# A change to a kernel

A Trainium2 kernel in raw Bass. Each change is traced through the code before it is run; then its result is given, and at the end why.

## The inputs

From the reference program:

~~~python
D_MODEL = 1024
BATCH = 1
SEQ = 512
DEPTH = 1
MLA_HEADS = 8
MLA_Q_LORA = 256
MLA_KV_LORA = 128
MLA_NOPE = 64
MLA_ROPE = 32
MLA_V = 64
MLA_QK = MLA_NOPE + MLA_ROPE
MLA_WIDTH = MLA_HEADS * MLA_V
ROPE_THETA = 10000.0
FOX_HEADS = 8
FOX_HEAD_DIM = 64
FOX_WIDTH = FOX_HEADS * FOX_HEAD_DIM
Q_BLOCK = 128
IN_SPLIT_SIZES = (MLA_Q_LORA, MLA_KV_LORA, MLA_ROPE, FOX_WIDTH, FOX_WIDTH, FOX_WIDTH, FOX_HEADS, D_MODEL, D_MODEL)
IN_COLS = MLA_Q_LORA + MLA_KV_LORA + MLA_ROPE + 3 * FOX_WIDTH + FOX_HEADS + 2 * D_MODEL
N_EXPERTS = 64
N_GROUPS = 8
TOPK_GROUPS = 4
TOP_K = 6
D_EXPERT = 256
D_SHARED = 256
ROUTED_SCALE = 2.5
EXPERT_BLOCK = 128
N_MOD = 6
NORM_EPS = 1e-6
NEG_INF = -1e30
HEAD_DIM = 64
H_NSA = 4
H_DIL = 6
H_SB = 6
DIL_PAIRS = ((128, 1), (512, 4), (2048, 16))
N_DIL_GROUPS = len(DIL_PAIRS)
H_PER_DIL = H_DIL // N_DIL_GROUPS
CMP_LEN = 32
CMP_STRIDE = 16
CMP_HIDDEN = 128
SEL_BLOCK = 64
SEL_TOPK = 16
WIN_NSA = 512
D_FF = 4 * D_MODEL
RMS_EPS = 1e-6
def setup_inputs(seed=0):
    out = dict(first_inputs(seed))
    for name, value in second_inputs(seed + 1).items():
        if name != "x":
            out[name + "_2"] = value
    return out
def setup_inputs(seed=0):
    import zlib
    import numpy as np
    out = dict(_drawn_inputs(seed))
    spreads = {}
    factors = {'g_mix_norm': 3.141,
     'g_q_lat': 8.0,
     'g_kv_lat': 6.682,
     'norm_mix_2': 4.624,
     'norm_mlp_2': 3.387,
     'qk_gain_nsa_2': 8.0,
     'qk_gain_dil_2': 8.0,
     'cmp_pe_2': 2.871}
    for name, (base, spread) in spreads.items():
        noise = np.random.default_rng([zlib.crc32(name.encode()), seed]).standard_normal(out[name].shape)
        drawn = base * np.exp(spread * noise) if base else spread * noise
        out[name] = jnp.asarray(drawn.astype(out[name].dtype))
    for name, factor in factors.items():
        out[name] = (out[name] * factor).astype(out[name].dtype)
    return out
~~~

## The kernel

This version passes the check below. Parts that the changes do not touch are left out, as marked.

~~~python
from contextlib import ExitStack, contextmanager
import concourse.bass as bass
from concourse import mybir
F32 = mybir.dt.float32
BF16 = mybir.dt.bfloat16
I32 = mybir.dt.int32
U32 = mybir.dt.uint32
ACT = mybir.ActivationFunctionType
ALU = mybir.AluOpType
AX = mybir.AxisListType
P = 128
S = 512
NT = S // P
D = 1024
# ... lines 15 to 18 left out
Q_LORA, KV_LORA, ROPE, NOPE, DH = 256, 128, 32, 64, 64
# ... lines 20 to 29 left out
H_NSA, H_DIL, H_SB = 4, 6, 6
# ... lines 31 to 37 left out
        self.eng, self.sem, self.base, self.n = eng, sem, 0, 0
# ... lines 39 to 44 left out
        self.nc, self.ctx, self.stage_sems = nc, ctx, []
# ... lines 46 to 55 left out
    def sb(self, name, shape, dt=F32, ctx=None):
        return (ctx or self.ctx).enter_context(self.nc.sbuf_tensor(name, shape, dt))
# ... lines 58 to 61 left out
def setup_stage(g, io):
    nc = g.nc
    with g.stage() as st:
# ... lines 65 to 80 left out
        def _(sp):
# ... lines 82 to 92 left out
            with sp.Fori(0, NS // 3 - 1) as i:
                for j in range(3):
                    sp.wait_ge(s_ps, 3 * i + j + 1)
                    sp.dma_start(w[:, j], wmod[:, :, bass.ds((3 * i + j + 3) * 512, 512)]).then_inc(s_w[j], 16)
# ... lines 97 to 101 left out
        def _(dve):
# ... lines 103 to 105 left out
            nc.vector.tensor_copy(g.identb[:], g.ident[:])
# ... lines 107 to 110 left out
            with dve.Fori(0, NS // 3) as i:
                for j in range(3):
                    dve.wait_ge(s_ps, 3 * i + j + 1)
                    m = g.mod[:, bass.ds((3 * i + j) * 512, 512)]
# ... lines 115 to 130 left out
def norm_stage(g, name, gain, hT, scale=None, shift=None, h_dram=None, out_x=None):
    nc = g.nc
    with g.stage() as st:
# ... lines 134 to 154 left out
        def _(act):
# ... lines 156 to 160 left out
            if not out_x:
                for t in range(NT):
                    act.wait_ge(s_t, 2 * t + 1)
                    nc.scalar.copy(hT[:, 0:4, t * P:t * P + P], g.ps[:, 2 * t, :].rearrange("p (k q) -> p k q", k=4))
# ... lines 165 to 186 left out
        if not out_x:
            @block.tensor
            def _(pe):
                for t in range(NT):
                    pe.wait_ge(s_h, t + 1)
                    for half in range(2):
                        for k in range(4):
                            c = (4 * half + k) * P
                            tr = nc.tensor.transpose(g.ps[:, 2 * t + half, k * P:k * P + P], h[:, t, c:c + P], g.ident[:])
                        tr.then_inc(s_t, 1)
def turn_stage(g, name, rows, width, cols, dram=None):
    nc = g.nc
    n = width // P
    with g.stage() as st:
# ... lines 201 to 213 left out
        def _(pe):
            for k in range(n):
                if k >= 8:
                    pe.wait_ge((s_act, s_dve)[k % 2], (k - 8) // 2 + 1)
                for t in range(NT):
                    tr = nc.tensor.transpose(g.ps[:, k % 8, t * P:t * P + P], rows[:, t, k * P:k * P + P], g.ident[:])
                tr.then_inc(s_t, 1)
        @block.scalar
        def _(act):
            for k in range(0, n, 2):
                act.wait_ge(s_t, k + 1)
                nc.scalar.copy(cols[:, k, :], g.ps[:, k % 8, :]).then_inc(s_act, 1)
# ... lines 226 to 230 left out
def project1_stage(g, io, hT, t1):
# ... lines 232 to 235 left out
    with g.stage() as st:
# ... lines 237 to 253 left out
        def evacuate(copy, s, t):
            src = g.ps[:, (s % 2) * 4 + t, :]
            if s == 0:
                return copy(t1["lat"][:, t, :], src[:, 0:416])
# ... lines 258 to 260 left out
            if s == 2:
                return copy(qk[:, 1, t, :], src)
            if s == 3:
                return copy(t1["v_fox"][:, t, :], src)
# ... lines 265 to 310 left out
        def _(act):
            for s in range(n):
                for t in range(NT):
                    if owner(s, t) == "act":
                        act.wait_ge(s_ps, 4 * s + t + 1)
                        evacuate(nc.scalar.copy, s, t).then_inc(s_act, 1)
# ... lines 317 to 327 left out
def latent_stage(g, io, t1):
    nc = g.nc
    lat, rope = t1["lat"], t1["rope"]
    with g.stage() as st:
# ... lines 332 to 372 left out
        def _(act):
# ... lines 374 to 380 left out
            nc.scalar.activation(fg[:, 1, :], fg[:, 0, :], ACT.Exp).then_inc(s_acts, 1)
            act.wait_ge(s_acts, 1)
            nc.scalar.activation(fg[:, 2, :], fg[:, 1, :], ACT.Ln, bias=1.0).then_inc(s_fl, 1)
# ... lines 384 to 429 left out
        def _(pe):
            pe.wait_ge(s_n, NT)
            for k in range(3):
                for t in range(NT):
                    tr = nc.tensor.transpose(g.ps[:, k, t * P:t * P + P], lat[:, t, k * P:k * P + P], g.ident[:])
                tr.then_inc(s_t, 1)
def up_stage(g, io, t1):
    nc = g.nc
    MLA_SCALE = 96 ** -0.5
    with g.stage() as st:
# ... lines 440 to 486 left out
                    mm = nc.tensor.matmul(g.ps[:, 4 + m, :], wt[:, k, h:h + 4, :], latT[:, k, :],
                                          start=k == 0, stop=k == 1)
                mm.then_inc(s_ps, 1)
            for m in range(4):
                pe.wait_ge(s_act, m + 1)
                nc.tensor.matmul(g.ps[:, m, :], wk[:, 2 * m:2 * m + 2, :], latT[:, 2, :],
                                 start=True, stop=True).then_inc(s_ps, 1)
            for t in range(NT):
                pe.wait_ge(s_rot, t // 2 + 1)
                nc.tensor.matmul(g.ps[:, 4 + t, :], latT[:, 2, t * P:t * P + P], wv[:],
                                 start=True, stop=True).then_inc(s_ps, 1)
        @block.scalar
        def _(act):
            for m in range(4):
                act.wait_ge(s_ps, m + 1)
                nc.scalar.mul(qn[:, m, :], g.ps[:, m, :], MLA_SCALE).then_inc(s_act, 1)
            for m in range(4):
                act.wait_ge(s_ps, 9 + m)
                nc.scalar.copy(kn[:, m, :], g.ps[:, m, :]).then_inc(s_act, 1)
        @block.vector
        def _(dve):
            link = Chain(dve, s_dst)
            for m in range(2):
                dve.wait_ge(s_ps, 4 + 2 * m + 2)
                link(nc.vector.scalar_tensor_tensor(qp[:, m, 0, :], g.ps[:, 4 + 2 * m, :], MLA_SCALE,
                                                    t1["rope"][:, 0, :], ALU.mult, ALU.mult))
                link(nc.vector.scalar_tensor_tensor(qp[:, m, 1, :], g.ps[:, 5 + 2 * m, :], MLA_SCALE,
                                                    t1["rope"][:, 1, :], ALU.mult, ALU.mult))
                nc.vector.tensor_tensor(qp[:, m, 0, :], qp[:, m, 0, :], qp[:, m, 1, :], ALU.add).then_inc(s_rot, 1)
            for t in range(NT):
                dve.wait_ge(s_ps, 13 + t)
                nc.vector.tensor_copy(t1["v_mla"][:, t, :], g.ps[:, 4 + t, :])
def at_least(eng, sem, base, value):
    if not isinstance(base, int) or base + value > 0:
        eng.wait_ge(sem, base + value)
def turns(eng, heads, body):
    n = heads // 2
    body(0, 0, False)
    if n > 1:
        with eng.Fori(1, n) as i:
            body(i, 8 * i, False)
    body(n, 8 * n, True)
def lagging(base, u, lag, drain):
    if (isinstance(base, int) and base == 0 and u < lag) or (drain and u >= lag):
        return None
    return (u - lag) % 8, u < lag
def fetch_heads(g, eng, heads, q, kk, q_parts, k_parts, s_qk, s_s):
    def fetch(head, j):
        for dst, parts in ((q, q_parts), (kk, k_parts)):
            r = 0
            for src, n, row in parts:
                eng.dma_start(dst[r:r + n, j, :], src[bass.ds(row(head), n), :]).then_inc(s_qk[j], 16)
                r += n
    fetch(0, 0)
    fetch(1, 1)
    with eng.Fori(1, heads // 2) as i:
        for j in range(2):
            eng.wait_ge(s_s, 8 * i - 4 + 4 * j)
            fetch(2 * i + j, j)
# ... lines 546 to 557 stand in the diff
        s_s = g.sem(name + "_scores_ready")
        s_m = g.sem(name + "_max_ready")
        s_p = g.sem(name + "_probs_ready")
        s_t = g.sem(name + "_turned")
        s_pt = g.sem(name + "_turned_copied")
        s_o = g.sem(name + "_values_ready")
        s_rl = g.sem(name + "_reciprocal_ready")
        s_od = g.sem(name + "_out_done")
        loads = 16 * (len(q_parts) + len(k_parts))
        block = st.enter_context(nc.Block())
        @block.sync
        def _(sp):
            fetch_heads(g, sp, heads, q, kk, q_parts, k_parts, s_qk, s_s)
        @block.tensor
        def _(pe):
            def body(i, base, drain):
                for u in range(8):
                    j, t = u // 4, u % 4
                    n = (t + 1) * P
                    if not drain:
                        if t == 0:
                            pe.wait_ge(s_qk[j], loads * i + loads)
                        at_least(pe, s_p, base, u - 2)
                        mk, first = mask(i, t)
                        nc.tensor.matmul(g.ps[:, u % 3, 0:n], q[:, j, t * P:t * P + P], kk[:, j, 0:n],
                                         start=True, stop=False)
                        nc.tensor.matmul(g.ps[:, u % 3, first:n], g.identb[:], mk,
                                         start=False, stop=True).then_inc(s_s, 1)
                    if (at := lagging(base, u, LT, drain)) is not None:
                        a = at[0]
                        at_least(pe, s_p, base, u - LT + 1)
                        at_least(pe, s_pt, base, u - LT - 1)
                        for b in range(a % 4 + 1):
                            tr = nc.tensor.transpose(g.ps[:, 3 + a % 2, b * P:b * P + P], p[:, a % 4, b * P:b * P + P],
                                                     g.ident[:])
                        tr.then_inc(s_t, 1)
                    if (at := lagging(base, u, LV, drain)) is not None:
                        a, head = at[0], 2 * i + at[0] // 4 - 2 * at[1]
# ... lines 596 to 602 stand in the diff
        @block.scalar
        def _(act):
            def body(i, base, drain):
                for u in range(8):
                    n = (u % 4 + 1) * P
                    if not drain:
                        at_least(act, s_t, base, u - 3)
                        at_least(act, s_m, base, u + 1)
                        col = bass.ds(8 * i + u, 1)
                        nc.scalar.activation(p[:, u % 4, 0:n], g.ps[:, u % 3, 0:n], ACT.Exp, bias=stats[:, 0, col],
                                             accum_out=stats[:, 1, col]).then_inc(s_p, 1)
# ... lines 614 to 621 stand in the diff
        @block.vector
        def _(dve):
            def body(i, base, drain):
                for u in range(8):
                    if not drain:
                        at_least(dve, s_s, base, u + 1)
                        nc.vector.tensor_reduce(stats[:, 0, bass.ds(8 * i + u, 1)], g.ps[:, u % 3, 0:(u % 4 + 1) * P],
                                                AX.X, ALU.max, negate=True).then_inc(s_m, 1)
                    if (at := lagging(base, u, LV, drain)) is not None:
                        a, head = at[0], 2 * i + at[0] // 4 - 2 * at[1]
                        at_least(dve, s_p, base, u - LV + 1)
                        nc.vector.reciprocal(rl[:, a:a + 1], stats[:, 1, bass.ds(8 * i + u - LV, 1)]).then_inc(s_rl, 1)
                        at_least(dve, s_rl, base, u - LV + 1)
                        at_least(dve, s_o, base, u - LV + 1)
                        nc.vector.tensor_scalar(out(a % 4, head), g.ps[:, 5 + a % 2, 0:DH], rl[:, a:a + 1], None,
                                                ALU.mult).then_inc(s_od, 1)
            turns(dve, heads, body)
def merge_stage(g, io, oT, gates, merged):
    nc = g.nc
    with g.stage() as st:
        w = g.sb("wo", [P, 2, 4, D], ctx=st)
        part = g.sb("merge_part", [P, 2, 2, 512], ctx=st)
        s_w = g.sem("wo_loaded")
        s_ps = g.sem("merge_ready")
        s_ev = g.sem("merge_evacuated")
        s_dve = g.sem("merge_dve_steps")
        block = st.enter_context(nc.Block())
        @block.sync
        def _(sp):
            for j, key in enumerate(("w_o_mla", "w_o_fox")):
                sp.dma_start(w[:, j], io[key][0].rearrange("(k p) n -> p k n", p=P)).then_inc(s_w, 16)
        @block.tensor
        def _(pe):
            pe.wait_ge(s_w, 32)
            for c in range(8):
                t, n = c // 2, c % 2
                if c >= 4:
                    pe.wait_ge(s_ev, c - 3)
                for j in range(2):
                    for k in range(4):
                        mm = nc.tensor.matmul(g.ps[:, 2 * (c % 4) + j, :], oT[:, 4 * j + k, t * P:t * P + P],
                                              w[:, j, k, n * 512:n * 512 + 512], start=k == 0, stop=k == 3)
                mm.then_inc(s_ps, 1)
        @block.vector
        def _(dve):
            link = Chain(dve, s_dve)
            for c in range(8):
                t, n = c // 2, c % 2
                dve.wait_ge(s_ps, c + 1)
                for j in range(2):
                    col = j * D + n * 512
                    ins = nc.vector.tensor_tensor(part[:, c % 2, j, :], g.ps[:, 2 * (c % 4) + j, :],
                                                  gates[:, t, col:col + 512], ALU.mult)
                    if j == 0:
                        link(ins)
                link(ins)
                nc.vector.tensor_tensor(merged[:, t, n * 512:n * 512 + 512], part[:, c % 2, 0, :], part[:, c % 2, 1, :],
                                        ALU.add).then_inc(s_ev, 1)
def add_product_stage(g, name, colsT, w_dram, kt, gate=None):
    nc = g.nc
    with g.stage() as st:
        w = g.sb(name + "_w", [P, kt, D], ctx=st)
        part = g.sb(name + "_part", [P, 8, 512], ctx=st)
        s_w = g.sem(name + "_w_loaded")
        s_ps = g.sem(name + "_ready")
        s_dve = g.sem(name + "_dve_steps")
        block = st.enter_context(nc.Block())
        @block.sync
        def _(sp):
            sp.dma_start(w[:], w_dram.rearrange("(k p) n -> p k n", p=P)).then_inc(s_w, 16)
        @block.tensor
        def _(pe):
            pe.wait_ge(s_w, 16)
            for c in range(8):
                t, n = c // 2, c % 2
                for k in range(kt):
# ... lines 698 to 721 left out
def block1_mixer(g, io, dbg):
    nc = g.nc
    with ExitStack() as a:
# ... lines 725 to 730 left out
        with ExitStack() as b:
# ... lines 732 to 748 left out
            attention_stage(g, "mla", H1, [(qn, NOPE, lambda h: h * NOPE), (qp, ROPE, lambda h: h * ROPE)],
                            [(kn, NOPE, lambda h: h * NOPE), (kpe, ROPE, lambda h: h * 0)],
                            lambda b, h: t1["v_mla"][:, b, bass.ds(h * DH, DH)],
                            lambda t, h: o[:, t, bass.ds(h * DH, DH)], causal)
            fqa2, fka2 = fqa.rearrange("h r s -> (h r) s"), fka.rearrange("h r s -> (h r) s")
            attention_stage(g, "fox", H1, [(fq, DH, lambda h: h * DH), (fqa2, 2, lambda h: h * 2)],
                            [(fk, DH, lambda h: h * DH), (fka2, 2, lambda h: h * 2)],
                            lambda b, h: t1["v_fox"][:, b, bass.ds(h * DH, DH)],
                            lambda t, h: o[:, t, bass.ds(h * DH + HW, DH)], causal)
# ... lines 758 to 765 left out
def shared_stage(g, io, hT, acc):
    nc = g.nc
    with g.stage() as st:
# ... lines 769 to 801 left out
        def _(act):
# ... lines 803 to 805 left out
            for c in range(0, 8, 2):
                act.wait_ge(s_ps, 5 + c)
                nc.scalar.copy(acc[:, c // 2, 0:512], g.ps[:, c, :])
# ... lines 809 to 819 left out
def route_stage(g, io, hT, r):
    nc = g.nc
    with g.stage() as st:
# ... lines 823 to 873 left out
        def _(pool):
# ... lines 875 to 877 left out
            for t in range(NT):
                for k in range(TOPK):
                    pool.indirect_dma_start(
                        r["row_asg"], bass.IndirectOffsetOnAxis(ap=r["dest"][:, t, k:k + 1], axis=0),
# ... lines 882 to 978 left out
def expert_stage(g, io, r):
    nc = g.nc
    R = 4
    STEPS = BLOCKS + 4
    with g.stage() as st:
# ... lines 984 to 997 left out
        s_x = [g.sem(f"rows_gathered{i}") for i in range(2)]
# ... lines 999 to 1024 left out
        def _(sp):
            used = used_blocks(sp)
            def fetch(b, u):
                e = sp.value_load(r["be_row"][0:1, bass.ds(b, 1)], min_val=0, max_val=E - 1)
                sp.dma_start(wgu[:, u, :, 0:F], wg_d[bass.ds(e, 1)].rearrange("a p k f -> p (a k) f")).then_inc(s_w[u], 16)
                sp.dma_start(wgu[:, u, :, F:2 * F], wu_d[bass.ds(e, 1)].rearrange("a p k f -> p (a k) f")).then_inc(s_w[u], 16)
                sp.dma_start(wd[:, u], wd_d[bass.ds(e, 1)].rearrange("a p k n -> p (a k) n")).then_inc(s_w[u], 16)
# ... lines 1032 to 1040 left out
        def _(pool):
            used = used_blocks(pool)
            def gather(b, u, first, i=0):
                if not (first and u < 2):
                    pool.wait_ge(s_xt, b - 1)
                nc.gpsimd.tensor_copy(idx[:, u % 2:u % 2 + 1], r["row_tok"][:, bass.ds(b, 1)]).then_inc(s_i, 1)
                pool.wait_ge(s_i, b + 1)
                pool.sem_inc(s_seen, 1)
                pool.indirect_dma_start(xg[:, u % 2, :], None, r["h"],
                                        bass.IndirectOffsetOnAxis(ap=idx[:, u % 2:u % 2 + 1], axis=0)).then_inc(s_x[u % 2], 16)
            def scatter(b, u):
                pool.wait_ge(s_ya, b - 3)
                pool.wait_ge(s_yd, b - 3)
                nc.gpsimd.tensor_copy(oidx[:, u % 2:u % 2 + 1], r["row_asg_cols"][:, bass.ds(b - 4, 1)]).then_inc(s_oi, 1)
                pool.wait_ge(s_oi, b - 3)
                pool.sem_inc(s_seen, 1)
                pool.indirect_dma_start(r["y"], bass.IndirectOffsetOnAxis(ap=oidx[:, u % 2:u % 2 + 1], axis=0),
# ... lines 1058 to 1070 left out
        def _(pe):
            used = used_blocks(pe)
            def turn_rows(b, u, i, first):
                pe.wait_ge(s_x[u % 2], 32 * i + 16 * (u // 2) + 16)
# ... lines 1075 to 1077 left out
                for k in range(KD):
                    tr = nc.tensor.transpose(g.ps[:, k // 4, (k % 4) * P:(k % 4) * P + P],
                                             xg[:, u % 2, k * P:k * P + P], g.ident[:])
                tr.then_inc(s_xt, 1)
# ... lines 1082 to 1092 left out
            def step(b, u, first, i):
# ... lines 1094 to 1106 left out
                for k in range(2):
                    tr = nc.tensor.transpose(g.ps[:, 4, k * P:k * P + P], h[:, k * P:k * P + P], g.ident[:])
                tr.then_inc(s_ht, 1)
# ... lines 1110 to 1121 left out
        def _(act):
            used = used_blocks(act)
            def copy_rows(b, u):
                act.wait_ge(s_xt, b + 1)
                nc.scalar.copy(xT[:, u % 2, 0:4, :], g.ps[:, 0, :].rearrange("p (k q) -> p k q", k=4)).then_inc(s_xa, 1)
            def copy_y(b, u, first, i):
# ... lines 1128 to 1131 left out
                nc.scalar.copy(y[:, o, 0:512], g.ps[:, 5, :]).then_inc(s_ya, 1)
            def step(b, u, first, i):
# ... lines 1134 to 1141 left out
                nc.scalar.copy(hT[:, u % 2], g.ps[:, 4, 0:2 * P].rearrange("p (k q) -> p k q", k=2)).then_inc(s_hc, 1)
# ... lines 1143 to 1234 left out
def project2_stage(g, io, hT, p2):
# ... lines 1236 to 1238 left out
    with g.stage() as st:
# ... lines 1240 to 1263 left out
        def _(act):
            for s, (c, width) in enumerate(slabs):
                for t in range(2):
                    act.wait_ge(s_ps, 4 * s + t + 1)
                    nc.scalar.copy(p2[:, t, c:c + width], g.ps[:, (s % 2) * 4 + t, 0:width]).then_inc(s_act, 1)
# ... lines 1269 to 1276 left out
def heads2_stage(g, io, p2, qk, gates):
# ... lines 1278 to 1281 left out
    with g.stage() as st:
# ... lines 1283 to 1296 left out
        def _(act):
            nc.scalar.mul(qk[:, :, Q_SB * DH:K_SB * DH], p2[:, :, C2_C:C2_C + 384], DH ** -0.5)
            nc.scalar.copy(qk[:, :, K_SB * DH:KV_CMP * DH], p2[:, :, C2_C + 384:C2_C + 768])
            nc.scalar.copy(qk[:, :, KV_CMP * DH:], p2[:, :, C2_KV:C2_KV + 128])
# ... lines 1301 to 1327 left out
def compressed_stage(g, io, kvT, qT, o_c):
    nc = g.nc
    N = N_CMP
    L = 32
    with g.stage() as st:
# ... lines 1333 to 1343 left out
        mk = g.sb("cmp_mask", [P, 2, NT, 32], ctx=st)
# ... lines 1345 to 1361 left out
        s_x = g.sem("cmp_exponentials_ready")
        s_p = g.sem("cmp_probs_ready")
        s_t = g.sem("cmp_turned")
        s_tc = g.sem("cmp_turned_copied")
        s_o = g.sem("cmp_values_ready")
# ... lines 1367 to 1369 left out
        def _(sp):
# ... lines 1371 to 1377 left out
            sp.dma_start(mk[:], io["const_cmp_mask"]).then_inc(s_w, 16)
# ... lines 1379 to 1381 left out
        def _(pe):
# ... lines 1383 to 1398 left out
            pe.wait_ge(s_p, 1)
            for b in range(4):
                for i in range(4 * b, 4 * b + 4):
                    tr = nc.tensor.transpose(g.ps[0:N, b, (i % 4) * P:(i % 4) * P + P], p[:, i, :], g.ident[:])
                tr.then_inc(s_t, 1)
            for i in range(4 * H_NSA):
# ... lines 1405 to 1408 left out
                if i % 8 == 7:
                    mm.then_inc(s_o, 1)
        @block.scalar
        def _(act):
            act.wait_ge(s_th, 1)
            nc.scalar.activation(hid[:, 1], hid[:, 1], ACT.Tanh, scale=0.7978845608028654).then_inc(s_tg, 1)
            act.wait_ge(s_ms, 1)
            nc.scalar.activation(ms[:, 2:3], ms[:, 1:2], ACT.Sqrt).then_inc(s_rt, 1)
            act.wait_ge(s_e, 1)
            nc.scalar.activation(p[:], p[:], ACT.Exp).then_inc(s_x, 1)
            for b in range(4):
                act.wait_ge(s_t, b + 1)
                nc.scalar.copy(pT[:, 4 * b:4 * b + 4, :], g.ps[0:N, b, :].rearrange("p (i q) -> p i q", q=P)).then_inc(s_tc, 1)
        @block.vector
        def _(dve):
            link = Chain(dve, s_dve)
            v = nc.vector
            dve.wait_ge(s_w, 160)
            src = kvT.rearrange("p (n b) -> p b n", b=16)
            for a in range(2):
                link(v.tensor_tensor(un[:, 16 * a:16 * a + 16, :], src[:, :, a:a + N],
                                     pe_[:, 16 * a:16 * a + 16].unsqueeze(2).broadcast_to([P, 16, N]), ALU.add))
            dve.sem_inc(s_un, 1)
            dve.wait_ge(s_hid, 2)
            link(v.tensor_copy(hid[:, 0], g.ps[:, 0:2, 0:N]))
            link(v.tensor_tensor(hid[:, 1], hid[:, 0], hid[:, 0], ALU.mult))
            link(v.tensor_scalar(hid[:, 1], hid[:, 1], 0.044715, 1.0, ALU.mult, ALU.add))
            v.tensor_tensor(hid[:, 1], hid[:, 1], hid[:, 0], ALU.mult).then_inc(s_th, 1)
            dve.wait_ge(s_tg, 1)
            link(v.tensor_scalar(hid[:, 1], hid[:, 1], 1.0, 0.5, ALU.add, ALU.mult))
            v.tensor_tensor(hid[:, 0], hid[:, 0], hid[:, 1], ALU.mult).then_inc(s_ge, 1)
            dve.wait_ge(s_kv, 2)
            v.tensor_copy(vc[:], g.ps[0:N, 3, 0:DH])
            link(v.tensor_copy(kc[:, 1, :], g.ps[0:N, 2, 0:DH]))
            link(v.tensor_tensor(kc[:, 2, :], kc[:, 1, :], kc[:, 1, :], ALU.mult))
            link(v.tensor_reduce(ms[:, 0:1], kc[:, 2, :], AX.X, ALU.add))
            v.tensor_scalar(ms[:, 1:2], ms[:, 0:1], 1.0 / DH, EPS, ALU.mult, ALU.add).then_inc(s_ms, 1)
            dve.wait_ge(s_rt, 1)
            link(v.reciprocal(ms[:, 3:4], ms[:, 2:3]))
            v.scalar_tensor_tensor(kc[:, 0, :], kc[:, 1, :], ms[:, 3:4], gain[:], ALU.mult, ALU.mult).then_inc(s_kn, 1)
            dve.wait_ge(s_kt, 1)
            v.tensor_copy(kcT[0:DH, 0:N], g.ps[0:DH, 4, 0:N]).then_inc(s_kc, 1)
            dve.wait_ge(s_s, 1)
            for h in range(H_NSA):
                ins = v.tensor_tensor(p[:, 4 * h:4 * h + 4, :], g.ps[:, 5, 4 * h * N:4 * (h + 1) * N].rearrange("p (i n) -> p i n", n=N),
                                      mk[:, 1, :, 0:N], ALU.add)
            link(ins)
            link(v.tensor_reduce(m[:, 0, :], p[:], AX.X, ALU.max))
            v.tensor_tensor(p[:], p[:], m[:, 0, :].unsqueeze(2).broadcast_to([P, 16, N]), ALU.subtract).then_inc(s_e, 1)
            dve.wait_ge(s_x, 1)
            for h in range(H_NSA):
                ins = v.tensor_tensor(p[:, 4 * h:4 * h + 4, :], p[:, 4 * h:4 * h + 4, :], mk[:, 0, :, 0:N], ALU.mult)
            link(ins)
            link(v.tensor_reduce(m[:, 1, :], p[:], AX.X, ALU.add))
            link(v.tensor_scalar(m[:, 1, :], m[:, 1, :], 1e-30, None, ALU.max))
            link(v.reciprocal(m[:, 2, :], m[:, 1, :]))
            v.tensor_tensor(p[:], p[:], m[:, 2, :].unsqueeze(2).broadcast_to([P, 16, N]), ALU.mult).then_inc(s_p, 1)
            for b in range(2):
                dve.wait_ge(s_o, b + 1)
# ... lines 1468 to 1474 stand in the diff
        la = g.sb("sb_log", [P, 2, S], ctx=st)
        sp_ = g.sb("sb_softplus", [P, 2, S], ctx=st)
# ... lines 1477 to 1483 stand in the diff
        s_ex = g.sem("sb_exp_ready")
        s_ln = g.sem("sb_log_ready")
        s_sp = g.sem("sb_softplus_ready")
        s_su = g.sem("sb_sums_ready")
        s_x = g.sem("sb_exponents_ready")
        s_p = g.sem("sb_weights_ready")
        s_t = g.sem("sb_turned")
        s_pt = g.sem("sb_turned_copied")
        s_o = g.sem("sb_values_ready")
        s_od = g.sem("sb_out_done")
        s_one = g.sem("sb_ones_ready")
        loads = 16 * (len(q_parts) + len(k_parts))
        block = st.enter_context(nc.Block())
        @block.sync
        def _(sp):
            fetch_heads(g, sp, heads, q, kk, q_parts, k_parts, s_qk, s_s)
        @block.tensor
        def _(pe):
            def body(i, base, drain):
                for u in range(8):
                    j, t = u // 4, u % 4
                    n = (t + 1) * P
                    if not drain:
                        if t == 0:
                            pe.wait_ge(s_qk[j], loads * i + loads)
                        at_least(pe, s_x, base, u - 2)
                        mk, first = mask(i, t)
                        nc.tensor.matmul(g.ps[:, u % 3, 0:n], q[:, j, t * P:t * P + P], kk[:, j, 0:n],
                                         start=True, stop=False)
                        nc.tensor.matmul(g.ps[:, u % 3, first:n], g.identb[:], mk,
                                         start=False, stop=True).then_inc(s_s, 1)
                    if (at := lagging(base, u, LT, drain)) is not None:
                        a = at[0]
                        at_least(pe, s_p, base, u - LT + 1)
                        at_least(pe, s_pt, base, u - LT - 1)
                        for b in range(a % 4 + 1):
                            tr = nc.tensor.transpose(g.ps[:, 3 + a % 2, b * P:b * P + P], p[:, a % 4, b * P:b * P + P],
                                                     g.ident[:])
                        tr.then_inc(s_t, 1)
                    if (at := lagging(base, u, LV, drain)) is not None:
                        a, head = at[0], 2 * i + at[0] // 4 - 2 * at[1]
# ... lines 1525 to 1531 stand in the diff
        @block.scalar
        def _(act):
            def body(i, base, drain):
                for u in range(8):
                    if not drain:
                        z, l = g.ps[:, u % 3, 0:(u % 4 + 1) * P], la[:, u % 2, 0:(u % 4 + 1) * P]
                        at_least(act, s_s, base, u + 1)
                        at_least(act, s_sp, base, u - 1)
                        nc.scalar.activation(l, z, ACT.Abs).then_inc(s_ab, 1)
                        at_least(act, s_ab, base, u + 1)
                        nc.scalar.activation(l, l, ACT.Exp, scale=-1.0).then_inc(s_ex, 1)
                        at_least(act, s_ex, base, u + 1)
                        nc.scalar.activation(l, l, ACT.Ln, bias=1.0).then_inc(s_ln, 1)
                    if (at := lagging(base, u, 1, drain)) is not None:
                        a = at[0]
                        n = (a % 4 + 1) * P
                        at_least(act, s_x, base, u)
                        at_least(act, s_t, base, u - 4)
                        nc.scalar.activation(p[:, a % 4, 0:n], su[:, a % 2, 0:n], ACT.Exp).then_inc(s_p, 1)
            turns(act, heads, body)
        @block.vector
        def _(dve):
            nc.vector.memset(ones[:], 1.0).then_inc(s_one, 1)
            dve.wait_ge(s_one, 1)
            def body(i, base, drain):
                for u in range(8):
                    n = (u % 4 + 1) * P
                    if not drain:
                        z = g.ps[:, u % 3, 0:n]
                        s, c = sp_[:, u % 2, 0:n], su[:, u % 2, 0:n]
                        at_least(dve, s_ln, base, u + 1)
                        nc.vector.scalar_tensor_tensor(s, z, 0.0, la[:, u % 2, 0:n], ALU.max, ALU.add).then_inc(s_sp, 1)
                        at_least(dve, s_sp, base, u + 1)
                        at_least(dve, s_p, base, u - 1)
                        nc.vector.tensor_tensor_scan(c[:, ::-1], ones[:, 0:n], s[:, ::-1], 0.0, ALU.mult,
                                                     ALU.add).then_inc(s_su, 1)
                        at_least(dve, s_su, base, u + 1)
                        nc.vector.tensor_tensor(c, z, c, ALU.subtract).then_inc(s_x, 1)
# ... lines 1570 to 1577 stand in the diff
                        a, head = at[0], 2 * i + at[0] // 4 - 2 * at[1]
                        at_least(dve, s_o, base, u - LV + 1)
                        nc.vector.tensor_copy(out(a % 4, head), g.ps[:, 5 + a % 2, 0:DH]).then_inc(s_od, 1)
            turns(dve, heads, body)
def gather_heads_stage(g, o_c, o_nsa, o_dil, stats, gates, cat):
    nc = g.nc
    with g.stage() as st:
        lse = g.sb("lse", [P, 24], ctx=st)
        tmp = g.sb("gated", [P, 2, H_NSA, DH], ctx=st)
        al = g.sb("alpha", [P, 3, 8], ctx=st)
        mx = g.sb("lse_max", [P, 3, 8], ctx=st)
        s_ln = g.sem("log_sums_ready")
        s_e = g.sem("lse_exponents_ready")
        s_x = g.sem("lse_exponentials_ready")
        s_dve = g.sem("gather_dve_steps")
        block = st.enter_context(nc.Block())
        @block.scalar
        def _(act):
            nc.scalar.activation(lse[:], stats[:, 1, :], ACT.Ln).then_inc(s_ln, 1)
            act.wait_ge(s_e, 1)
            nc.scalar.activation(al[:], al[:], ACT.Exp).then_inc(s_x, 1)
        @block.vector
        def _(dve):
            link = Chain(dve, s_dve)
            v = nc.vector
            dve.wait_ge(s_ln, 1)
            link(v.tensor_tensor(lse[:], lse[:], stats[:, 0, :], ALU.subtract))
            link(v.tensor_tensor(mx[:, 0, :], lse[:, 0:8], lse[:, 8:16], ALU.max))
            link(v.tensor_tensor(mx[:, 0, :], mx[:, 0, :], lse[:, 16:24], ALU.max))
            v.tensor_tensor(al[:], lse[:].rearrange("p (g a) -> p g a", a=8), mx[:, 0:1, :].broadcast_to([P, 3, 8]),
                            ALU.subtract).then_inc(s_e, 1)
            for t in range(NT):
                gt = gates[:, t, :].rearrange("p (h b) -> p h b", b=3)
                c3 = cat[:, t, 0:256].rearrange("p (h d) -> p h d", d=DH)
                branches = [o_c[:].rearrange("p (h t) d -> p t h d", t=NT)[:, t]]
                branches += [o_nsa[:, t, 256 * j:256 * j + 256].rearrange("p (h d) -> p h d", d=DH) for j in range(2)]
                for j, o in enumerate(branches):
                    gb = gt[:, :, j:j + 1].broadcast_to([P, H_NSA, DH])
                    if j == 0:
                        link(v.tensor_tensor(c3, o, gb, ALU.mult))
                    else:
                        link(v.tensor_tensor(tmp[:, 0], o, gb, ALU.mult))
                        link(v.tensor_tensor(c3, c3, tmp[:, 0], ALU.add))
            dve.wait_ge(s_x, 1)
            link(v.tensor_tensor(mx[:, 1, :], al[:, 0, :], al[:, 1, :], ALU.add))
            link(v.tensor_tensor(mx[:, 1, :], mx[:, 1, :], al[:, 2, :], ALU.add))
            link(v.reciprocal(mx[:, 2, :], mx[:, 1, :]))
            link(v.tensor_tensor(al[:], al[:], mx[:, 2:3, :].broadcast_to([P, 3, 8]), ALU.mult))
            for t in range(NT):
                for h in range(2):
                    dst = cat[:, t, 256 + h * DH:256 + h * DH + DH]
                    a = 4 * h + t
                    for grp in range(3):
                        o = o_dil[:, t, (2 * grp + h) * DH:(2 * grp + h) * DH + DH]
                        if grp == 0:
                            link(v.tensor_scalar(dst, o, al[:, 0, a:a + 1], None, ALU.mult))
                        else:
                            link(v.scalar_tensor_tensor(dst, o, al[:, grp, a:a + 1], dst, ALU.mult, ALU.add))
def mlp_up_stage(g, io, hT, u):
    nc = g.nc
    NS = FF // 512
    w_up = io["w_up_2"][0].rearrange("(k p) n -> p k n", p=P)
    with g.stage() as st:
        w = g.sb("w_up", [P, 2, KD, 512], ctx=st)
# ... lines 1642 to 1647 left out
        def _(sp):
            for j in range(2):
                sp.dma_start(w[:, j], w_up[:, :, j * 512:j * 512 + 512]).then_inc(s_w[j], 16)
            with sp.Fori(1, NS // 2) as i:
                for j in range(2):
                    sp.wait_ge(s_ps, 8 * i - 4 + 4 * j)
                    sp.dma_start(w[:, j], w_up[:, :, bass.ds((2 * i + j) * 512, 512)]).then_inc(s_w[j], 16)
        @block.tensor
        def _(pe):
            def body(i, base):
                for j in range(2):
                    pe.wait_ge(s_w[j], 16 * i + 16)
                    for m in range(4):
                        c = 4 * j + m
                        at_least(pe, s_sq, base, c - 7)
# ... lines 1663 to 1670 left out
        def _(act):
            with act.Fori(0, NS // 2) as i:
                for c in range(8):
                    act.wait_ge(s_ps, 8 * i + c + 1)
                    dst = u[:, bass.ds(8 * i + c, 1), :].rearrange("p a s -> p (a s)")
                    nc.scalar.activation(dst, g.ps[:, c, :], ACT.Relu).then_inc(s_re, 1)
        @block.vector
        def _(dve):
            with dve.Fori(0, NS // 2) as i:
                for c in range(8):
                    dve.wait_ge(s_re, 8 * i + c + 1)
                    dst = u[:, bass.ds(8 * i + c, 1), :].rearrange("p a s -> p (a s)")
                    nc.vector.tensor_tensor(dst, dst, dst, ALU.mult).then_inc(s_sq, 1)
def mlp_down_stage(g, io, u, out):
# ... lines 1685 to 1687 left out
    with g.stage() as st:
# ... lines 1689 to 1691 left out
        s_x = g.sem("x_ready")
# ... lines 1693 to 1696 left out
        def _(sp):
# ... lines 1698 to 1702 left out
            for n in range(2):
                sp.wait_ge(s_x, NT * n + NT)
# ... lines 1705 to 1717 left out
        def _(dve):
            for n in range(2):
                for t in range(NT):
                    dve.wait_ge(s_ps, NT * (4 * n + 3) + t + 1)
                    xs = g.x[:, t, n * 512:n * 512 + 512]
                    nc.vector.tensor_tensor(xs, g.ps[:, 4 * n + t, :], xs, ALU.add).then_inc(s_x, 1)
def block2(g, io, dbg, out):
    colsT = g.dram("heads_T", [N_COLS * DH, S])
    with ExitStack() as a:
# ... lines 1727 to 1743 left out
        stats = g.sb("dil_stats", [P, 2, 4 * H_DIL], ctx=a)
# ... lines 1745 to 1747 left out
        for j, (nm, kh) in enumerate((("sel", K_SEL), ("win", K_WIN))):
            attention_stage(g, nm, H_NSA, [(colsT, DH, lambda h: (h + Q_NSA) * DH), (aq, 2, lambda h: (h + H_DIL) * 2)],
                            [(colsT, DH, lambda h, kh=kh: h * 0 + kh * DH), (ak, 2, lambda h: h * 0)],
                            lambda b, h, j=j: p2[:, b, C2_KV + (3 + 2 * j) * DH:C2_KV + (4 + 2 * j) * DH],
                            lambda t, h, j=j: o_nsa[:, t, bass.ds(h * DH + 256 * j, DH)], causal)
        attention_stage(g, "dil", H_DIL, [(colsT, DH, lambda h: (h + Q_DIL) * DH), (aq, 2, lambda h: h * 2)],
                        [(colsT, DH, lambda h: (h + K_DIL) * DH), (ak, 2, lambda h: h * 0)],
                        lambda b, h: p2[:, b, bass.ds(h * DH + C2_B + 768, DH)],
                        lambda t, h: o_dil[:, t, bass.ds(h * DH, DH)],
                        lambda i, t: (g.mask[:, bass.ds(i + 2, 1), 384 - t * P:512].rearrange("p a s -> p (a s)"), 0),
                        stats=stats)
        stick_stage(g, H_SB, [(colsT, DH, lambda h: (h + Q_SB) * DH)], [(colsT, DH, lambda h: (h + K_SB) * DH)],
                    lambda b, h: p2[:, b, bass.ds(h * DH + C2_C + 768, DH)],
                    lambda t, h: cat[:, t, bass.ds(h * DH + 384, DH)],
                    lambda i, t: (g.mask[:, 1, 384:512], t * P))
        gather_heads_stage(g, o_c, o_nsa, o_dil, stats, gates, cat)
# ... lines 1764 to 1778 left out
def build(nc, io, out, dbg={}, upto=9):
    with ExitStack() as ctx:
        g = Ctx(nc, ctx)
        g.ps = ctx.enter_context(nc.psum_tensor("ps", [P, 8, 512], F32))
        g.x = g.sb("x", [P, NT, D])
        g.ident = g.sb("ident", [P, P])
        g.identb = g.sb("identb", [P, P], BF16)
# ... lines 1786 to 1810 left out
def constants():
# ... lines 1812 to 1829 left out
    return {"const_ident": np.eye(P, dtype=f), "const_tri": np.triu(np.ones((P, P), f), 1), "const_mask": mask,
            "const_rope": rope, "const_iota": iota, "const_alibi_q": alibi_q.reshape(20, S), "const_alibi_k": alibi_k,
            "const_alibi_c": alibi_c, "const_cmp_mask": cmp_mask.astype(f),
            "const_assignments": (np.arange(TOPK * S, dtype=np.int32).reshape(TOPK, NT, P).transpose(2, 1, 0)).copy(),
# ... lines 1834 to 1848 left out
~~~

## The check

Each version is built for the chip and then run in the instruction-level simulator with its race detector on. The run must end, and the outputs must be finite and agree with the reference within bounds. A version can fail by a data race, a semaphore race, a deadlock, NaN or inf, wrong values, a read of memory that it has not written, or a refusal by the build. The simulator fills memory that was never written with NaN and refuses most reads of bytes that still belong to an earlier tile.

## Change 1, to the kernel above

~~~diff
--- before.py
+++ after.py
@@ -546,12 +546,12 @@
 def attention_stage(g, name, heads, q_parts, k_parts, v, out, mask, stats=None):
     nc = g.nc
     K = sum(n for _, n, _ in q_parts)
-    LT, LV = 2, 3
+    LT, LV = 2, 4
     with g.stage() as st:
         q = g.sb(name + "_q", [K, 2, S], ctx=st)
         kk = g.sb(name + "_k", [K, 2, S], ctx=st)
         p = g.sb(name + "_p", [P, 4, S], ctx=st)
-        pt = g.sb(name + "_pt", [P, 2, NT, P], ctx=st)
+        pt = g.sb(name + "_pt", [P, 4, NT, P], ctx=st)
         stats = g.sb(name + "_stats", [P, 2, 4 * heads], ctx=st) if stats is None else stats
         rl = g.sb(name + "_rl", [P, 8], ctx=st)
         s_qk = [g.sem(f"{name}_qk_loaded{i}") for i in range(2)]
@@ -596,7 +596,7 @@
                         at_least(pe, s_pt, base, u - LV + 1)
                         at_least(pe, s_od, base, u - LV - 1)
                         for b in range(a % 4 + 1):
-                            mm = nc.tensor.matmul(g.ps[:, 5 + a % 2, 0:DH], pt[:, a % 2, b, :], v(b, head),
+                            mm = nc.tensor.matmul(g.ps[:, 5 + a % 2, 0:DH], pt[:, a % 4, b, :], v(b, head),
                                                   start=b == 0, stop=b == a % 4)
                         mm.then_inc(s_o, 1)
             turns(pe, heads, body)
@@ -614,8 +614,8 @@
                     if (at := lagging(base, u, LT, drain)) is not None:
                         a = at[0]
                         at_least(act, s_t, base, u - LT + 1)
-                        at_least(act, s_o, base, u - LT - 1)
-                        nc.scalar.copy(pt[:, a % 2, 0:a % 4 + 1, :],
+                        at_least(act, s_o, base, u - LT - 3)
+                        nc.scalar.copy(pt[:, a % 4, 0:a % 4 + 1, :],
                                        g.ps[:, 3 + a % 2, 0:(a % 4 + 1) * P].rearrange("p (b s) -> p b s", s=P)
                                        ).then_inc(s_pt, 1)
             turns(act, heads, body)
@@ -1468,7 +1468,7 @@
                 v.tensor_copy(o_c[:, 8 * b:8 * b + 8, :], g.ps[:, 6 + b, :].rearrange("p (i d) -> p i d", d=DH))
 def stick_stage(g, heads, q_parts, k_parts, v, out, mask):
     nc = g.nc
-    LT, LV = 3, 4
+    LT, LV = 3, 5
     with g.stage() as st:
         q = g.sb("sb_q", [DH, 2, S], ctx=st)
         kk = g.sb("sb_k", [DH, 2, S], ctx=st)
@@ -1477,7 +1477,7 @@
         su = g.sb("sb_sums", [P, 2, S], ctx=st)
         ones = g.sb("sb_ones", [P, S], ctx=st)
         p = g.sb("sb_p", [P, 4, S], ctx=st)
-        pt = g.sb("sb_pt", [P, 2, NT, P], ctx=st)
+        pt = g.sb("sb_pt", [P, 4, NT, P], ctx=st)
         s_qk = [g.sem(f"sb_qk_loaded{i}") for i in range(2)]
         s_s = g.sem("sb_scores_ready")
         s_ab = g.sem("sb_abs_ready")
@@ -1525,7 +1525,7 @@
                         at_least(pe, s_pt, base, u - LV + 1)
                         at_least(pe, s_od, base, u - LV - 1)
                         for b in range(a % 4 + 1):
-                            mm = nc.tensor.matmul(g.ps[:, 5 + a % 2, 0:DH], pt[:, a % 2, b, :], v(b, head),
+                            mm = nc.tensor.matmul(g.ps[:, 5 + a % 2, 0:DH], pt[:, a % 4, b, :], v(b, head),
                                                   start=b == 0, stop=b == a % 4)
                         mm.then_inc(s_o, 1)
             turns(pe, heads, body)
@@ -1570,8 +1570,8 @@
                     if (at := lagging(base, u, LT, drain)) is not None:
                         a = at[0]
                         at_least(dve, s_t, base, u - LT + 1)
-                        at_least(dve, s_o, base, u - LT - 1)
-                        nc.vector.tensor_copy(pt[:, a % 2, 0:a % 4 + 1, :],
+                        at_least(dve, s_o, base, u - LT - 3)
+                        nc.vector.tensor_copy(pt[:, a % 4, 0:a % 4 + 1, :],
                                               g.ps[:, 3 + a % 2, 0:(a % 4 + 1) * P].rearrange("p (b s) -> p b s", s=P)
                                               ).then_inc(s_pt, 1)
                     if (at := lagging(base, u, LV, drain)) is not None:
~~~

### Trace

1. The diff, hunk by hunk.
- Attention constants: `LT, LV = 2, 3` becomes `2, 4`, so the value product runs one unit later. `pt` grows from `[P, 2, NT, P]` to `[P, 4, NT, P]`.
- Attention PE: the value matmul reads `pt[:, a % 4, b, :]`. PSUM banks 5 and 6 and the wait expressions keep their text, but the expressions with `LV` change value.
- Attention ACT: the `s_o` wait goes from `u - LT - 1` to `u - LT - 3`, and the copy writes slot `a % 4`.
- Stick: `LV` goes from 4 to 5, and `pt` gets four slots.
- Stick PE: the values read slot `a % 4`.
- Stick DVE: the copy waits `u - LT - 3` on `s_o` and writes slot `a % 4`.

2. Units and heads. Let U be the global unit, base + u. In attention, PE step U does scores U, transpose U-2 and values U-4. For u=0..3 after the first turn, `a` is 4..7 and the head is 2i+1-2 = 2i-1, which is right. For u=4..7, `a` is 0..3 and the head is 2i. In the drain, `lagging` admits u=0..3, so units 8n-4..8n-1 are finished. In stick, u=0 gives a=3 and head 2i-2, which is unit 8i-5; u=1..4 gives a=4..7 and head 2i-1. The drain there runs u=0..4. Every unit gets exactly one value product.

3. Are the four `pt` slots protected? Attention ACT at step U copies unit U-2 into slot (U-2)%4, whose last reader is values U-6. The wait `at_least(act, s_o, base, u - LT - 3)` asks for s_o >= U-5, so values 0..U-6 are complete. At U=6, slot 0 needs s_o >= 1, and unit 0 is unit 6-6. The values side waits s_pt >= U-3, so copy U-4 is done. Stick: the copy of U-3 waits s_o >= U-6, which covers U-7, the prior holder of the slot. Both counts fit, and a modulus of 8 leaves slots continuous over turns.

4. Banks 3 to 6. Transpose U-2 waits s_pt >= U-3, covering copy U-4, the last user of that bank. Values U-4 waits `s_od` >= U-5, covering U-6, the last user of bank 5 + a%2. `rl` has eight columns: reciprocal U-4 reuses the column of U-12, and the DVE has by then passed s_o waits that require PE progress gated on far later `s_od` counts. These places hold. The new reciprocal index `8 * i + u - LV` starts at 0 for u=4 and ends at 8n-1.

5. Could the larger lag block? ACT step U needs s_m >= U+1 (from scores U) and transpose U-2, both issued in PE step U before values U-4. Its new s_o need is U-5, reached in PE step U-2. PE scores U need exp U-3. The DVE needs values U-4 at its step U. In stick, the DVE copy of U-3 needs the transpose in PE step U, while the values wait only for copy U-5. No cycle appears.

6. What else did the old value wait order? Score banks are `g.ps[:, u % 3, 0:n]` with u local to the turn. The sequence is 0,1,2,0,1,2,0,1 and then 0,1,2 again. At a turn boundary, u=0 reuses bank 0 from u=6, only two units back, and u=1 reuses bank 1 from u=7, also two back. The guard `at_least(pe, s_p, base, u - 2)` covers exp units 0..U-3, enough for distance three but not for distance two.

Concrete case, U=8 (i=1, u=0). Scores 8 write bank 0. The last readers of bank 0 are the unit 6 `tensor_reduce` and the unit 6 exp `nc.scalar.activation(p[:, u % 4, 0:n], g.ps[:, u % 3, 0:n], ACT.Exp, ...)`. The wait for scores 8 is s_p >= 6, meaning exps 0..5. Exp 6 needs s_p >= 7.

7. Was that closed indirectly before? With LV=3, PE step 7 did values 4 and waited s_pt >= 5, the copy of unit 4. ACT makes that copy in its step 6, after exp 6. The Trainium skill's PSUM page says the ScalarE queue is strict FIFO, so that copy's increment followed exp 6, and exp 6 itself had waited s_m >= 7. The old wait thus covered both readers of bank 0.

With LV=4, PE step 7 does values 3 and waits s_pt >= 4. That is the copy of unit 3, made in ACT step 5 after exp 5 only. Exp 6 comes next on ACT and no wait includes it.

8. Does another PE wait before scores 8 supply exp 6? Step 7 has score wait s_p >= 5; transpose 5 with s_p >= 6 and s_pt >= 4; values 3 with s_pt >= 4 and s_od >= 2. Step 8 has s_qk[0] >= 2*loads, whose fetch on SP waited s_s >= 4 and no ACT semaphore, and s_p >= 6. None reaches exp 6 or reduce 6. For U=9 (u=1, bank 1, prior unit 7), the steps before it wait at most s_p >= 7 and s_pt >= 5, where exp 7 needs s_p >= 8. The same gap exists again, and at every later turn.

9. Is it likely in time too? After the copy of unit 3, ACT starts exp 6 over 384 columns. PE is released by that same copy, runs the two transposes of unit 5 and the four short value matmuls of unit 3, then writes scores 8 into bank 0, columns 0..127. The score matmul may overwrite logits that exp 6 still reads. The PSUM page also calls a TensorE write against a ScalarE read of one bank and quadrant a `PSUM_COLLISION`.

10. Stick, briefly. Scores U wait s_x >= U-2, covering the last reader of unit U-3. Formerly values in PE step U-1 waited s_pt >= U-4, the DVE copy of U-5 in DVE step U-2, issued after the subtract of U-2. Now the wait is s_pt >= U-5, from DVE step U-3. The transpose wait, s_p >= U-3, gives exp U-4 from ACT step U-3, and it does not help. At u=0 and u=1 the reads of bank 0 or 1 by `Abs`, the max-add and the subtract are open against new scores.

11. Space: each `pt` grows by 2*4*128*4 = 4096 bytes per partition. The total cannot be formed from the printed lines. Operands keep their engines, dtypes and memories.

12. Weighing. Slots, heads and drain are right. The longer lag removes the only ordering between scores U and the bank's readers at distance two across a turn boundary. The first occurrence should be unit 8 of the "mla" stage, ahead of the stick stage. Wrong values could follow, but the unordered PSUM access is met first and holds for the dependency graph whatever the timing. The forecast is a data race on score banks 0 and 1.

Verdict before the run: it fails with a data race (chance of passing: 4 in 100).

### Result

The version failed with a data race.

~~~text
PsumBankConflict: PSUM bank conflict (core 0): PE WRITE(ps) and the earlier DVE READ(ps) both use PSUM bank 0, partitions 0-31, and nothing orders them: the earlier instruction is DVE instruction #104 and engine PE is only synchronized with DVE instructions through #103.
Prior Instruction I-1666 : DVE TensorReduce wait:S[mla_scores_ready]>=7 out=[dt.float32@mla_stats_set+6:[[64, 128], [1, 1]]] in=[dt.float32@ps_set:[[4096, 128], [1, 384]]] op=AluOpType.max axis=AxisListType.X negate=True  update:S[mla_max_ready]++1
Current Instruction I-1237 :  PE Matmult wait:S[mla_probs_ready]>=R[PE_tmp_1234] out=[dt.float32@ps_set:[[4096, 128], [1, 128]]] in=[dt.float32@mla_k_set:[[1024, 96], [1, 128]], dt.float32@mla_q_set:[[1024, 96], [1, 128]]] start_tensor_calc=True stop_tensor_calc=False tile_size=(128, 128) tile_position=(0, 0) 
~~~

## Trying a fix

Steps 6 to 8 found it: PE I-1237 is scores 8, and DVE I-1666, waiting `mla_scores_ready` >= 7, is the unit 6 reduce, #104, of bank 0; PE knows DVE through #103. The `u < 2` scores need `s_p`, and in stick `s_x` (step 10), at U-1.

~~~diff
--- before.py
+++ after.py
@@ -578,5 +578,5 @@
                         if t == 0:
                             pe.wait_ge(s_qk[j], loads * i + loads)
-                        at_least(pe, s_p, base, u - 2)
+                        at_least(pe, s_p, base, u - 1 if u < 2 else u - 2)
                         mk, first = mask(i, t)
                         nc.tensor.matmul(g.ps[:, u % 3, 0:n], q[:, j, t * P:t * P + P], kk[:, j, 0:n],
@@ -1507,5 +1507,5 @@
                         if t == 0:
                             pe.wait_ge(s_qk[j], loads * i + loads)
-                        at_least(pe, s_x, base, u - 2)
+                        at_least(pe, s_x, base, u - 1 if u < 2 else u - 2)
                         mk, first = mask(i, t)
                         nc.tensor.matmul(g.ps[:, u % 3, 0:n], q[:, j, t * P:t * P + P], kk[:, j, 0:n],
~~~

Scores 8 now wait for exp 6, itself behind reduce 6, and scores 9 for exp 7; stick's subtract likewise follows `Abs` and the max-add. The first turn gains no wait. Exp U-2 and subtract U-2 need only PE work from steps before U, so no cycle forms. The remaining risk is a fault in a later stage that the first one hid, or a limit in left-out lines; slots and banks otherwise count out. Chance of passing: 93 in 100.

The patched version passed the check.

The pass confirms both patched waits together; neither was tested alone, and the patched version was not run on a chip. It cures the fault: from the second turn on, the first two scores follow their bank's last readers, as before the change, with no order beyond what three banks need. It gives up only letting those scores start before exp U-2, or stick's subtract U-2, is done. The longer lag and four `pt` slots stay.

## Why change 1 failed

Two engines that use one PSUM bank and quadrant must be ordered; the Trainium skill's PSUM page gives that rule. Before the change nothing written for the score banks kept it at a turn boundary: the values' wait on `s_pt` did, a wait meant for `pt`. That page makes overlap on a chip a collision with wrong reads, so a chip is exposed too whenever timing overlaps; not run.

The trace in hindsight. Steps 6 to 8 decided it and hold: distance two at the turn boundary, the old cover through `s_pt`, and the search of the PE waits that left the readers open. The failing run settles the "mla" stage against the reduce. The pair with exp 6 (step 9), the repeat at unit 9 and the stick stage (step 10) were not shown by a failing run, but follow from the same counts. The patched version orders all of them. Its pass, and the absence of a deadlock in it, say nothing about chip timing.

To carry over. When a pipeline lag is lengthened, recount for each rotating bank or buffer which waits cover its last uses, reads and writes alike, above all where a modulus does not divide the turn length, because a wait meant for another buffer may have supplied that order.
